# A change to a kernel

A Trainium2 kernel in raw Bass. Each change is traced through the code before it is run; then its result is given, and at the end why.

## The inputs

From the reference program:

~~~python
D_MODEL = 1024
BATCH = 1
SEQ = 256
DEPTH = 2
GRID_W = 64
CTX_LEN = 256
EPS = 1e-6
ROPE_THETA = 10000.0
F32 = jnp.float32
A_HEADS = 4
A_QK_DIM = 64
A_V_DIM = 2 * A_QK_DIM
A_WIDTH = A_HEADS * A_V_DIM
A_PROJ = 2 * (A_HEADS * 2 * A_QK_DIM) + A_WIDTH
Q_BLOCK = 128
B_HEADS = 8
B_HEAD = 64
B_WIDTH = B_HEADS * B_HEAD
B_DECAY_LORA = 64
B_AAA_LORA = 64
B_GATE_LORA = 128
B_GN_EPS = 64e-5
B_PROJ = 3 * B_WIDTH + B_DECAY_LORA + B_AAA_LORA + B_GATE_LORA
C_HEADS = 8
C_HEAD = 64
C_WIDTH = C_HEADS * C_HEAD
C_GROUPS = 2
C_REP = C_HEADS // C_GROUPS
C_STATE = 128
C_CONV = 5
C_CHUNK = 128
C_CONV_DIM = C_WIDTH + 2 * C_GROUPS * C_STATE
C_PROJ = C_WIDTH + C_CONV_DIM + 2 * C_HEADS
D_HEADS = 4
D_KEY = 64
D_VAL = 128
D_WIDTH = D_HEADS * D_VAL
D_GATE_LORA = 16
D_GATE_TAU = 16.0
D_CHUNK = 64
D_PROJ = 2 * D_HEADS * D_KEY + 2 * D_WIDTH + D_GATE_LORA
MLP_HIDDEN = 4 * D_MODEL
EVEN_IN = A_PROJ + B_PROJ
ODD_IN = C_PROJ + D_PROJ
MIX_WIDTH = A_WIDTH + B_WIDTH
def setup_inputs(seed=0):
    out = dict(first_inputs(seed))
    for name, value in second_inputs(seed + 1).items():
        if name != "x":
            out[name + "_2"] = value
    return out
def setup_inputs(seed=0):
    import zlib
    import numpy as np
    out = dict(_drawn_inputs(seed))
    spreads = {}
    factors = {'l0_norm1': 3.296,
     'l0_lam_q1': 4.634,
     'l0_lam_q2': 64.0,
     'l0_lam_k2': 4.171,
     'l0_subln': 10.654,
     'l0_w2_f': 8.0,
     'l0_w2_b': 8.0,
     'l0_a0': 8.0,
     'l0_k_k': 10.434,
     'l0_k_a': 3.922,
     'l0_lnx_w': 7.284,
     'l0_lnx_b': 43.844,
     'l1_conv_b': 6.772,
     'l1_d_skip': 200.0,
     'l1_ssm_norm': 28.752,
     'l1_gk_b_f': 8.0,
     'l1_gk_b_b': 8.0,
     'l1_gla_norm': 43.996,
     'sink_2': 8.0,
     'l0_norm2': 3.631,
     'l1_norm2': 5.185,
     'l1_dt_bias_f': 26.616,
     'l1_dt_bias_b': 29.624,
     'l1_a_log_b': 26.816,
     'l1_a_log_f': 8.0}
    for name, (base, spread) in spreads.items():
        noise = np.random.default_rng([zlib.crc32(name.encode()), seed]).standard_normal(out[name].shape)
        drawn = base * np.exp(spread * noise) if base else spread * noise
        out[name] = __import__('jax').numpy.asarray(drawn.astype(out[name].dtype))
    for name, factor in factors.items():
        out[name] = (out[name] * factor).astype(out[name].dtype)
    return out
~~~

## The kernel

This version passes the check below. Parts that the changes do not touch are left out, as marked.

~~~python
from contextlib import ExitStack
import numpy as np
import concourse.bass as bass
from concourse import mybir
F32 = mybir.dt.float32
F32R = mybir.dt.float32r
I32 = mybir.dt.int32
ALU = mybir.AluOpType
ACT = mybir.ActivationFunctionType
AX_X = mybir.AxisListType.X
P = 128
D = 1024
KT = D // P
LAT = 256
TOK = 512
CH = 128
NCH = TOK // CH
# ... lines 18 to 42 left out
def first_constants():
# ... lines 44 to 51 left out
    for n, (strict, incl) in enumerate(((j < i, j <= i), (j > i, j >= i))):
# ... lines 53 to 75 left out
def second_constants():
# ... lines 77 to 80 left out
    for n, m in enumerate((np.cos(ang), np.sin(ang))):
# ... lines 82 to 85 left out
    for n, m in enumerate((np.cos(ang), -np.sin(ang))):
# ... lines 87 to 108 left out
     ("g_pre_ffn_2", 16), ("g_post_ffn_2", 16)],
]
COL = {}
for _n, _tile in enumerate(ROWS):
    _r = 0
    for _name, _count in _tile:
# ... lines 115 to 121 stand in the diff
    def sem(self, what):
        s = self.nc.alloc_semaphore(f"{self.name}_{what}")
# ... lines 124 to 130 stand in the diff
        self.gpsimd, self.sync = self.block.gpsimd, self.block.sync
        return self
    def __exit__(self, *failed):
        self.block.__exit__(*failed)
        if failed[0]:
            return
# ... lines 137 to 140 left out
        self.net.cleared = self.sems
class Chain:
    def __init__(self, engine, sem):
        self.engine, self.sem, self.n = engine, sem, 0
    def __call__(self, step):
        self.n += 1
        step.then_inc(self.sem, 1)
        self.engine.wait_ge(self.sem, self.n)
# ... lines 149 to 166 left out
class Net:
    def __init__(self, nc, ctx, ins, out):
# ... lines 169 to 175 left out
        self.XT = sb("XT", [P, KT, TOK])
        self.HT = sb("HT", [P, KT, TOK])
        self.PT = sb("PT", [P, 32, TOK])
        self.OT = sb("OT", [P, KT, TOK])
# ... lines 180 to 187 left out
        self.DER = sb("DER", [P, 40])
# ... lines 189 to 198 left out
        self.SC = sb("SC", [P, 7900])
        self.HR, self.OR = (self.rounded(name, [P, KT, TOK]) for name in ("HT", "OT"))
        self.PR = self.rounded("PT", [P, 32, TOK])
        self.RINGR = self.rounded("RING", [P, SLOTS, KT * SW])
        self.SCR = self.rounded("SC", [P, 2 * KT * SW])
# ... lines 204 to 229 left out
def load_stage(net, first_weights):
    nc, ins = net.nc, net.ins
    rows = net.SC[:, 0:3 * P].rearrange("p (g m) -> p g m", m=P)
    tokens = net.PT[:, 0:2 * NCH, :].rearrange("p t m -> p (t m)").rearrange("p (t d) -> p t d", d=D)
    with Stage(net, "load") as st:
# ... lines 235 to 237 left out
        own = st.sem("dve_own")
        lam_exp, lam_sums, act_own = st.sem("lam_exp"), st.sem("lam_sums"), st.sem("act_own")
# ... lines 240 to 256 left out
        def _(act):
            n = 0
            for g, tile in enumerate(ROWS):
# ... lines 260 to 267 left out
            link = Chain(act, act_own)
            act.wait_ge(cols_ready, 3)
            for n, name in enumerate(("c", "c_ctx")):
# ... lines 271 to 274 left out
        def _(pool):
# ... lines 276 to 279 left out
            for n, name in enumerate(("l1_dt_bias_f", "l1_dt_bias_b", "l1_a_log_f", "l1_a_log_b",
                                      "l1_d_skip")):
                small.append((net.HEADROW[:, 8 * n:8 * n + 8], ins[name].partition_broadcast(P)))
            small.append((net.SINKROW[:, :], ins["sink_2"].rearrange("a b -> (a b)").partition_broadcast(P)))
            for n, name in enumerate(("l0_lam_q1", "l0_lam_k1", "l0_lam_q2", "l0_lam_k2")):
                small.append((net.LAMROW[:, n, :], ins[name].partition_broadcast(P)))
            for into, of in small:
                pool.dma_start(into, of).then_inc(smalls_in, 16)
# ... lines 288 to 295 left out
        def _(pe):
# ... lines 297 to 299 left out
            for g, tile in enumerate(ROWS):
# ... lines 301 to 312 left out
        def _(dve):
            link = Chain(dve, own)
            for g, tile in enumerate(ROWS):
# ... lines 316 to 323 left out
            nc.vector.tensor_scalar(net.DER[:, 0:14], mu, 0.5, None, ALU.mult)
            nc.vector.tensor_scalar(net.DER[:, 14:28], mu, -1.0, 1.0, ALU.mult, ALU.add)
            k_a = net.PAR[:, COL["l0_k_a"]:COL["l0_k_a"] + 4]
            nc.vector.tensor_scalar(net.DER[:, 28:32], k_a, -1.0, 1.0, ALU.mult, ALU.add)
            nc.vector.tensor_scalar(net.DER[:, 32:33], net.par("l0_subln"), 1.0 - LAM_INIT, None, ALU.mult)
# ... lines 329 to 334 left out
            nc.vector.tensor_reduce(net.LAM[:, 0:2], lam[:, :, 0, :], AX_X, ALU.add).then_inc(lam_sums, 1)
# ... lines 336 to 338 left out
def feed(net, sp, w, used, following, straight=False):
# ... lines 340 to 383 left out
def high_on_act(net, act, w, sems, x=None, take=None, straight=False):
# ... lines 385 to 403 left out
def low_on_dve(net, dve, w, sems, x=None, take=None, straight=False):
# ... lines 405 to 422 left out
def product_on_pe(net, pe, w, sems, x, widths, tile_free, straight=False):
# ... lines 424 to 454 left out
def modulation_stage(net, layer, w, following):
# ... lines 456 to 458 left out
    rows = net.SC[0:4, 0:SLOTS * SW].rearrange("p (s m) -> p s m", m=SW)
    with Stage(net, f"mod{layer}") as st:
        own, c_split, high_ready, split_ready = (st.sem("dve_own"), st.sem("c_split"), st.sem("high_ready"),
# ... lines 462 to 466 left out
        def _(sp):
            feed(net, sp, w, lambda i, s: (split_ready, SLOTS * i + s + 1), following)
# ... lines 469 to 518 left out
        def _(dve):
            link = Chain(dve, own)
# ... lines 521 to 533 left out
            link(nc.vector.tensor_tensor(net.MOD[:, :, :], columns_at,
                                         net.PAR[:, bias:bias + 48].unsqueeze(2).to_broadcast([P, 48, 2]), ALU.add))
            for h in range(2):
                gain = COL[f"l{layer}_norm{h + 1}"]
                link(nc.vector.scalar_tensor_tensor(net.AFF[:, h], net.MOD[:, 24 * h + 8:24 * h + 16, :], 1.0,
                                                    net.PAR[:, gain:gain + 8].unsqueeze(2).to_broadcast([P, KT, 2]),
                                                    ALU.add, ALU.mult))
        net.spent(w)
def ada_stage(net, layer, half, n):
    nc, square = net.nc, net.PT
    with Stage(net, f"ada{layer}{half}") as st:
        squared, summed, scaled = st.sem("squared"), st.sem("summed"), st.sem("scaled")
        rstd_ready, act_own = st.sem("rstd_ready"), st.sem("act_own")
        total, rstd = net.ps[0][:, 0:n], net.SC[:, 0:n]
        parts = [(0, 0)] + ([(1, LAT)] if n > LAT else [])
        @st.scalar
        def _(act):
            for t in range(KT):
                act.activation(square[:, t, 0:n], net.XT[:, t, 0:n], ACT.Square).then_inc(squared, 1)
            inverse_roots(act, Chain(act, act_own), rstd_ready, [(summed, 1, rstd, total, 1.0 / D, net.eps(EPS))])
            for t in range(KT):
                act.wait_ge(scaled, t + 1)
                for j, at in parts:
                    act.activation(net.HT[:, t, at:at + LAT], net.HT[:, t, at:at + LAT], ACT.Identity,
                                   bias=net.MOD[:, 24 * half + t, j:j + 1])
        @st.tensor
        def _(pe):
            for t in range(KT):
                pe.wait_ge(squared, t + 1)
                last = nc.tensor.matmul(total, net.const(C_ONES), square[:, t, 0:n], start=(t == 0), stop=(t == KT - 1))
            last.then_inc(summed, 1)
        @st.vector
        def _(dve):
            dve.wait_ge(rstd_ready, 1)
            for t in range(KT):
                for j, at in parts:
                    last = nc.vector.scalar_tensor_tensor(net.HT[:, t, at:at + LAT], net.XT[:, t, at:at + LAT],
                                                          net.AFF[:, half, t, j:j + 1], rstd[:, at:at + LAT],
                                                          ALU.mult, ALU.mult)
                last.then_inc(scaled, 1)
def project_stage(net, name, w, x, widths, dst, following, straight=False, dst_tile=lambda n: n):
# ... lines 575 to 578 left out
        def _(sp):
            feed(net, sp, w, lambda i, s: (sems.used[1], SLOTS * i + s + 1), following, straight)
        @st.tensor
        def _(pe):
            product_on_pe(net, pe, w, sems, x, widths, tile_free, straight)
        @st.scalar
        def _(act):
            for m in range(2):
                act.sem_inc(tile_free[m], SLOTS)
            def take(i, s, m):
                n = widths(i, s)
                act.wait_ge(sems.used[m], SLOTS * i + s + 1)
                act.activation(dst[:, dst_tile(2 * (SLOTS * i + s) + m), 0:n], net.ps[2 * s + m][:, 0:n],
                               ACT.Copy).then_inc(tile_free[m], 1)
            high_on_act(net, act, w, sems, x, take, straight)
        @st.vector
        def _(dve):
            low_on_dve(net, dve, w, sems, x, straight=straight)
# ... lines 597 to 603 left out
        def _(sp):
            feed(net, sp, w, lambda i, s: (sems.used[1], SLOTS * i + s + 1), following)
        @st.tensor
        def _(pe):
            product_on_pe(net, pe, w, sems, x, lambda i, s: n, raised)
        @st.scalar
        def _(act):
            for m in range(2):
                act.sem_inc(raised[m], SLOTS)
            def take(i, s, m):
                act.wait_ge(sems.used[m], SLOTS * i + s + 1)
                act.activation(hidden.whole[:, 2 * (SLOTS * i + s) + m, :], net.ps[2 * s + m][:, 0:n],
                               ACT.Relu).then_inc(raised[m], 1)
            high_on_act(net, act, w, sems, x, take)
# ... lines 618 to 635 left out
        def _(sp):
            feed(net, sp, w, lambda i, s: (sems.used[1], SLOTS * i + s + 1), following)
        @st.tensor
        def _(pe):
            product_on_pe(net, pe, w, sems, x, lambda i, s: n, tile_free)
        @st.scalar
        def _(act):
            high_on_act(net, act, w, sems, x)
        @st.vector
        def _(dve):
            for m in range(2):
                dve.sem_inc(tile_free[m], SLOTS)
            def take(i, s, m):
                dve.wait_ge(sems.used[m], SLOTS * i + s + 1)
                add_gated(net, 2 * (SLOTS * i + s) + m, net.ps[2 * s + m], 16, n)
            low_on_dve(net, dve, w, sems, x, take)
        net.spent(w)
def add_gated(net, tile, bank, gate, n):
    for j, at in ((0, 0), (1, LAT))[:n // LAT]:
        into = net.XT[:, tile, at:at + LAT]
        step = net.nc.vector.scalar_tensor_tensor(into, bank[:, at:at + LAT], net.MOD[:, gate + tile, j:j + 1], into,
                                                  ALU.mult, ALU.add)
# ... lines 658 to 664 left out
        def _(sp):
            feed(net, sp, w, lambda i, s: (sems.used[1], SLOTS * i + s + 1), following)
        @st.tensor
        def _(pe):
            deep_on_pe(net, pe, w, sems, x, n, tile_free)
        @st.scalar
        def _(act):
            high_on_act(net, act, w, sems)
        @st.vector
        def _(dve):
            for m in range(2):
                dve.sem_inc(tile_free[m], across)
            def take_last(i, s, m):
                if s % w.depth == w.depth - 1:
                    dve.wait_ge(sems.used[m], SLOTS * i + s + 1)
                    group = s // w.depth
                    take(2 * (across * i + group) + m, net.ps[2 * group + m]).then_inc(tile_free[m], 1)
            low_on_dve(net, dve, w, sems, take=take_last)
# ... lines 683 to 686 left out
        def _(sp):
            for s in range(w.first()):
                net.fetch(sp, w, 0, s)
def diff_prepare_stage(net):
    nc = net.nc
    values = net.SC[:, 0:2048].rearrange("p (t m) -> p t m", m=512)
    part = net.SC[:, 2048:2048 + 2 * LAT].rearrange("p (b m) -> p b m", m=LAT)
    with Stage(net, "diff_prepare") as st:
        rotated, added, turned, own = st.sem("rotated"), st.sem("added"), st.sem("turned"), st.sem("dve_own")
# ... lines 696 to 708 left out
        def _(act):
            for t in range(NCH):
                act.wait_ge(turned, t + 1)
                act.activation(values[:, t, :], net.ps[4 + t][:, :], ACT.Copy)
        @st.vector
        def _(dve):
            link = Chain(dve, own)
            for t in range(8):
                dve.wait_ge(rotated, t + 1)
                x = net.PT[:, t, 0:LAT]
                nc.vector.tensor_tensor(part[:, t % 2], net.ps[t % 4][:, 0:LAT], net.const(C_SINA, LAT),
                                        ALU.mult).then_inc(added, 1)
                link(nc.vector.tensor_tensor(x, x, net.const(C_COSA, LAT), ALU.mult))
                dve.wait_ge(added, t + 1)
# ... lines 723 to 728 stand in the diff
    mixed_t = net.SC[:, 5120:6144].rearrange("p (b k) -> p b k", b=2)
    stat = net.SC[:, 6144:6144 + 8 * 16].rearrange("p (u n) -> p u n", n=8)
    units = [(h, q) for h in range(4) for q in range(NCH)]
    first_key = lambda q: 0 if q < 2 else 2
    scale = 64 ** -0.5
    with Stage(net, "diff_attention") as st:
# ... lines 735 to 740 stand in the diff
                h, q = units[u]
                if u >= 2:
                    pe.wait_ge(exp_ready, 2 * (u - 1))
                k0 = first_key(q) * P
                for m in range(2):
                    rows = slice(64 * m, 64 * m + 64)
                    last = nc.tensor.matmul(net.ps[2 * (u % 2) + m][:, k0:TOK], net.PT[rows, h, P * q:P * q + P],
                                            net.PT[rows, 4 + h, k0:TOK], start=True, stop=True)
# ... lines 749 to 751 left out
            for u, (h, q) in enumerate(units):
# ... lines 753 to 770 left out
        def _(act):
            def exps(u):
# ... lines 773 to 776 left out
                for m in range(2):
                    act.activation(prob[:, u % 2, m, k0:TOK], net.ps[2 * (u % 2) + m][:, k0:TOK], ACT.Exp,
# ... lines 779 to 782 left out
            for u, (h, q) in enumerate(units):
# ... lines 784 to 787 left out
                act.activation(mixed_t[:, u % 2, k0:TOK], net.ps[4 + u % 2][:, k0:TOK],
# ... lines 789 to 792 left out
        def _(dve):
            link = Chain(dve, own)
            def maxima(u):
                k0 = first_key(units[u][1]) * P
                dve.wait_ge(scored, u + 1)
                for m in range(2):
                    link(nc.vector.reduce_max(stat[:, u, m:m + 1], net.ps[2 * (u % 2) + m][:, k0:TOK], AX_X))
# ... lines 800 to 803 left out
            for u, (h, q) in enumerate(units):
# ... lines 805 to 808 left out
                link(nc.vector.tensor_scalar(prob[:, u % 2, 1, k0:TOK], prob[:, u % 2, 1, k0:TOK],
# ... lines 810 to 812 left out
                nc.vector.scalar_tensor_tensor(mixed[:, u % 2, k0:TOK], prob[:, u % 2, 0, k0:TOK], stat[:, u, 4:5],
                                               prob[:, u % 2, 1, k0:TOK], ALU.mult, ALU.add).then_inc(mixed_ready, 1)
# ... lines 815 to 821 left out
def inverse_roots(act, own, ready, steps):
    for n, (sem, value, into, of, scale, eps) in enumerate(steps):
        act.wait_ge(sem, value)
        step = act.activation(into, of, ACT.Ln, scale=scale, bias=eps)
        if n + 1 < len(steps):
            step.then_inc(own.sem, 1)
            own.n += 1
    own(step)
    for _, _, into, _, _, _ in steps:
        act.activation(into, into, ACT.Exp, scale=-0.5).then_inc(ready, 1)
def group_norm_stage(net, name, groups, n, eps, adds=()):
    nc = net.nc
    with Stage(net, name) as st:
        squared, summed, rstd_ready = st.sem("squared"), st.sem("summed"), st.sem("rstd_ready")
        own, act_own = st.sem("dve_own"), st.sem("act_own")
        steps = [t for g in groups for t in zip(g[0], g[3])]
        @st.scalar
        def _(act):
            link = Chain(act, act_own)
            for src, square in steps:
                act.activation(square, src, ACT.Square).then_inc(squared, 1)
            inverse_roots(act, link, rstd_ready, [(summed, g + 1, squares[0], net.ps[g % 8][:, 0:n],
                                                   1.0 / (P * len(srcs)), net.eps(eps))
                                                  for g, (srcs, _, _, squares) in enumerate(groups)])
        @st.tensor
        def _(pe):
            at = 0
            for g, (srcs, _, _, squares) in enumerate(groups):
                for k, square in enumerate(squares):
                    at += 1
                    pe.wait_ge(squared, at)
                    last = nc.tensor.matmul(net.ps[g % 8][:, 0:n], net.const(C_ONES), square,
                                            start=(k == 0), stop=(k == len(squares) - 1))
                last.then_inc(summed, 1)
        @st.vector
        def _(dve):
            link = Chain(dve, own)
            for g, (srcs, dsts, gains, squares) in enumerate(groups):
                dve.wait_ge(rstd_ready, g + 1)
                for src, dst, gain in zip(srcs, dsts, gains):
                    last = nc.vector.scalar_tensor_tensor(dst, src, gain, squares[0], ALU.mult, ALU.mult)
                if adds:
                    link(last)
                for dst, x in zip(dsts, adds):
                    nc.vector.tensor_tensor(x, x, dst, ALU.add)
def rwkv_prepare_stage(net):
    nc = net.nc
# ... lines 869 to 904 stand in the diff
            for t in range(4):
                k = net.PT[:, k0 + t, :]
                dve.wait_ge(root_ready, t + 1)
                link(nc.vector.scalar_tensor_tensor(kk[:, t, :], k, net.par("l0_k_k", t), norm[:, t], ALU.mult, ALU.mult))
                dve.wait_ge(a_ready, t + 1)
                link(nc.vector.tensor_scalar(norm[:, t], b[:, t, :], net.par("l0_k_a", t), net.DER[:, 28 + t:29 + t],
                                             ALU.mult, ALU.add))
                link(nc.vector.tensor_tensor(k, k, norm[:, t], ALU.mult))
                link(nc.vector.tensor_tensor(b[:, t, :], b[:, t, :], kk[:, t, :], ALU.mult))
# ... lines 914 to 920 stand in the diff
            act.activation(net.PT[0:64, lora, :], net.PT[0:64, lora, :], ACT.Tanh).then_inc(tanh_ready, 1)
            act.activation(net.PT[:, gate, :], net.PT[:, gate, :], ACT.Sigmoid)
            for t in range(4):
                act.wait_ge(a_summed, t + 1)
                act.activation(b[:, t, :], net.ps[t][:, :], ACT.Sigmoid, bias=net.par("l0_a0", t)).then_inc(a_ready, 1)
            inverse_roots(act, link, root_ready, [(floor_ready, t + 1, norm[:, t], norm[:, t], 1.0, 0.0)
# ... lines 927 to 933 stand in the diff
            for t in range(4):
                pe.wait_ge(squared, t + 1)
                nc.tensor.matmul(net.ps[4 + t][:, :], net.const(C_BLK), square[:, t], start=True,
                                 stop=True).then_inc(normed, 1)
class RwkvMemory:
    def __init__(self, net):
# ... lines 940 to 942 left out
        self.kk, self.b = chunks(net.HT[:, 4:8, :]), chunks(net.PT[:, 26:30, :])
        self.kr = flat(net.PT[:, 0:8, :], 4096).rearrange("p (t c n m) -> p t c n m", t=4, c=NCH, n=2)
        self.bd, self.kd = chunks(net.PT[:, 8:12, :]), chunks(net.HT[:, 0:4, :])
        self.sig, self.cum = (net.SC[:, n:n + 2048].rearrange("p (t c m) -> p t c m", t=4, c=NCH) for n in (0, 2048))
        self.vtok = net.SC[:, 4096:6144].rearrange("p (c m) -> p c m", m=512)
        self.state = net.SC[:, 6144:6656].rearrange("p (t m) -> p t m", m=P)
        self.rhs, self.minus_u = net.SC[:, 6656:7168], net.SC[:, 7168:7680]
        small = net.SC[:, 7680:7680 + 64].rearrange("p (n t c) -> p n t c", n=4, t=4)
# ... lines 951 to 953 left out
        self.grams = [place.rearrange("p (h m) -> p h m", m=512) for place in (ring[:, 0:4096], net.SC[:, 0:4096])]
# ... lines 955 to 959 left out
def rwkv_decay_stage(net, d):
# ... lines 961 to 964 left out
    with Stage(net, f"rwkv_decay{d}") as st:
        summed, gated, cum_ready, exped, own = (st.sem("summed"), st.sem("gated"), st.sem("cum_ready"),
                                                st.sem("exped"), st.sem("dve_own"))
        turned, carry_ready = st.sem("turned"), st.sem("carry_ready")
        @st.tensor
        def _(pe):
            for t in range(4):
                nc.tensor.matmul(net.ps[t][:, :], net.LORA[0:64, d, P * t:P * t + P], net.PT[0:64, 24, :],
                                 start=True, stop=True).then_inc(summed, 1)
            if d == 0:
                for c in range(NCH):
                    for t in range(4):
                        last = nc.tensor.transpose(net.ps[4 + c][:, P * t:P * t + P], mem.v[:, t, c, :],
                                                   net.const(C_IDENT))
                    last.then_inc(turned, 1)
# ... lines 980 to 999 left out
        def _(dve):
            link = Chain(dve, own)
            ones = net.const(C_ONES)
            for t in range(4):
                dve.wait_ge(gated, t + 1)
                for c in range(NCH):
                    into, of = mem.cum[:, t, c, :], mem.sig[:, t, c, :]
                    if d:
                        into, of = into[:, ::-1], of[:, ::-1]
                    last = nc.vector.tensor_tensor_scan(into, ones, of, 0.0, ALU.mult, ALU.add)
# ... lines 1010 to 1017 left out
            for j in range(3):
                c, after = order[j], order[j + 1]
                link(nc.vector.tensor_tensor(mem.carry[:, :, j], mem.end[:, :, c], mem.mid[:, :, c], ALU.subtract))
                step = nc.vector.tensor_tensor(mem.carry[:, :, j], mem.carry[:, :, j], mem.mid[:, :, after], ALU.add)
# ... lines 1022 to 1029 left out
def rwkv_chunks_stage(net, d):
# ... lines 1031 to 1040 left out
    with Stage(net, f"rwkv_chunks{d}") as st:
# ... lines 1042 to 1049 left out
        own = st.sem("dve_own")
        @st.tensor
        def _(pe):
# ... lines 1053 to 1064 left out
            for j, c in enumerate(order):
# ... lines 1066 to 1125 left out
                if j < 3:
                    pe.wait_ge(tok_copied, 2 * (j + 1))
                    for h in EVEN_ODD:
                        t, rows = head(h)
                        into, v = net.ps[6][rows, 64 * t:64 * t + 64], slice(64 * h, 64 * h + 64)
                        nc.tensor.matmul(into, mem.ktok[:, v], mem.vtok[:, c, v], start=True, stop=False)
                        last = nc.tensor.matmul(into, mem.btok[:, v], mem.minus_u[:, v], start=False, stop=True)
                    last.then_inc(state_summed, 1)
                for h in range(8):
                    t, rows = head(h)
                    into, v = net.ps[7][rows, P * t:P * t + P], slice(64 * h, 64 * h + 64)
# ... lines 1137 to 1139 left out
                    nc.tensor.matmul(into, mem.vtok[:, c, v], gram[:, h, 384:512], start=(j == 0), stop=False)
                    last = nc.tensor.matmul(into, mem.minus_u[:, v], gram[:, h, 128:256], start=False, stop=True)
# ... lines 1142 to 1157 left out
        def _(act):
            for j in range(NCH):
# ... lines 1160 to 1171 left out
                if j < 3:
                    for n, (bank, part) in enumerate(((net.ps[4], mem.btok), (net.ps[5], mem.ktok))):
# ... lines 1174 to 1178 left out
        def _(dve):
            link = Chain(dve, own)
# ... lines 1181 to 1197 left out
            for j, c in enumerate(order):
# ... lines 1199 to 1211 left out
                if j < 3:
# ... lines 1213 to 1215 left out
                    sums = net.ps[6][:, 0:256].rearrange("p (t m) -> p t m", m=64)
# ... lines 1217 to 1221 left out
                    for o in (0, 64):
                        block = mem.state[o:o + 64, :, o:o + 64]
                        link(nc.vector.tensor_tensor(block, block, sums[o:o + 64], ALU.add))
# ... lines 1225 to 1228 left out
                else:
                    nc.vector.tensor_tensor(mem.out[:, :, c, :], mem.out[:, :, c, :], four(net.ps[7]),
                                            ALU.add).then_inc(out_taken, 1)
def rwkv_finish_stage(net):
# ... lines 1233 to 1238 left out
    with Stage(net, "rwkv_finish") as st:
# ... lines 1240 to 1242 left out
        root_ready, own, act_own = st.sem("root_ready"), st.sem("dve_own"), st.sem("act_own")
        bonus_used = st.sem("bonus_used")
        @st.gpsimd
        def _(pool):
            pool.tensor_tensor(rk[:, :, :], r, k, ALU.mult).then_inc(rk_ready, 1)
# ... lines 1248 to 1264 left out
        def _(act):
            link = Chain(act, act_own)
# ... lines 1267 to 1275 left out
        def _(dve):
            link = Chain(dve, own)
            for t in range(4):
                dve.wait_ge(mean_ready, t + 1)
                nc.vector.scalar_tensor_tensor(y[:, t, :], net.ps[t][:, :], -1.0 / 64, y[:, t, :], ALU.mult,
                                               ALU.add).then_inc(centred, 1)
            dve.wait_ge(squared, 4)
            for t in range(4):
                dve.wait_ge(root_ready, t + 1)
                link(nc.vector.tensor_tensor(y[:, t, :], y[:, t, :], rstd[:, t, :], ALU.mult))
                link(nc.vector.tensor_scalar(y[:, t, :], y[:, t, :], net.par("l0_lnx_w", t), net.par("l0_lnx_b", t),
                                             ALU.mult, ALU.add))
                dve.wait_ge(bonus_ready, t + 1)
                link(nc.vector.tensor_tensor(rstd[:, t, :], net.ps[t][:, :], v[:, t, :], ALU.mult))
                link(nc.vector.tensor_tensor(y[:, t, :], y[:, t, :], rstd[:, t, :], ALU.add))
                dve.wait_ge(gate_ready, t + 1)
                link(nc.vector.tensor_tensor(y[:, t, :], y[:, t, :], net.ps[4 + t][:, :], ALU.mult))
def odd_projection(w):
# ... lines 1294 to 1296 left out
    return (Weights(3, 0, lambda i, s: views[SLOTS * i + s]),
            lambda i, s: LAT if SLOTS * i + s in latents_only else TOK)
class SsdMemory:
    def __init__(self, net):
        sc = net.SC
# ... lines 1302 to 1305 left out
        self.acc = sc[:, 1600:2624].rearrange("p (b m) -> p b m", m=TOK)
# ... lines 1307 to 1311 left out
        ht = net.HT[:, :, :].rearrange("p t m -> p (t m)")
# ... lines 1313 to 1316 left out
def ssd_steps_stage(net):
    nc, mem = net.nc, SsdMemory(net)
    with Stage(net, "ssd_steps") as st:
        dt_raw, down_ready, own, act_own = st.sem("dt_raw"), st.sem("down_ready"), st.sem("dve_own"), st.sem("act_own")
# ... lines 1321 to 1326 left out
        def _(pe):
            for c in range(NCH):
                for kt in range(KT):
                    last = nc.tensor.matmul(net.ps[0][:, 16 * c:16 * c + 16], net.HT[:, kt, CH * c:CH * c + CH],
                                            net.WDG[:, kt, 0:16], start=(kt == 0), stop=(kt == KT - 1))
            last.then_inc(dt_raw, 1)
            for kt in range(KT):
                last = nc.tensor.matmul(net.ps[1][0:16, :], net.WDG[:, kt, 16:32], net.HT[:, kt, :],
# ... lines 1335 to 1344 left out
        def _(act):
            act.activation(mem.e_a, net.HEADROW[:, 16:32], ACT.Exp).then_inc(e_a_ready, 1)
            act.wait_ge(abs_ready, 1)
            act.activation(mem.e, mem.e, ACT.Exp, scale=-1.0).then_inc(e_ready, 1)
            act.wait_ge(down_ready, 1)
            act.activation(mem.gate_down, net.ps[1][0:16, :], ACT.Copy)
            act.wait_ge(cum_ready, 1)
            for into, of in ((mem.e_cum, mem.cum), (mem.e_tot, mem.tot), (mem.to_end, mem.to_end)):
                act.activation(into, of, ACT.Exp)
# ... lines 1354 to 1378 left out
def ssd_conv_stage(net):
    nc, mem = net.nc, SsdMemory(net)
    with Stage(net, "ssd_conv") as st:
        summed, silu_ready, turned, own = st.sem("summed"), st.sem("silu_ready"), st.sem("turned"), st.sem("dve_own")
        @st.vector
        def _(dve):
            link = Chain(dve, own)
            for t in range(8):
# ... lines 1387 to 1393 left out
                for k in (0, 1, 3, 4):
                    o = k - 2
                    to, of = slice(max(0, -o), LAT - max(0, o)), slice(max(0, o), LAT - max(0, -o))
# ... lines 1397 to 1412 left out
        def _(pe):
            pe.wait_ge(silu_ready, 6)
            for c in range(NCH):
                for n, (first, count) in enumerate(((4, 4), (8, 2))):
                    for t in range(count):
                        last = nc.tensor.transpose(net.ps[2 * c + n][:, P * t:P * t + P],
                                                   net.PT[:, first + t, CH * c:CH * c + CH], net.const(C_IDENT))
                    last.then_inc(turned, 1)
def ssd_scan_stage(net):
# ... lines 1422 to 1426 left out
    with Stage(net, "ssd_scan") as st:
# ... lines 1428 to 1432 left out
        served, served_used, own = st.sem("served"), st.sem("served_used"), st.sem("dve_own")
# ... lines 1434 to 1478 left out
        def _(pool):
            for c in range(2):
                for d in range(2):
                    pool.tensor_tensor(heads(mem.xdt[:, c, d, :]), heads(mem.xtok[:, c, :]),
                                       wide(mem.dt[:, c, 8 * d:8 * d + 8]), ALU.mult).then_inc(xdt_ready, 1)
        @st.scalar
        def _(act):
            for c in range(2):
                act.wait_ge(row_used, 4 * (c + 1))
                act.activation(mem.att[:, c], mem.att[:, c], ACT.Exp).then_inc(exp_ready, 1)
        @st.vector
        def _(dve):
# ... lines 1491 to 1500 left out
            for n, (d, c) in enumerate(updates):
# ... lines 1502 to 1508 left out
                else:
# ... lines 1510 to 1514 left out
                    nc.vector.tensor_tensor(mem.state[:, d, :], mem.state[:, d, :], net.ps[6 + d][:, :],
                                            ALU.add).then_inc(state_ready, 1)
                    to = serves[n][1]
                    dve.wait_ge(served, n - 1)
                    into = mem.y[:, to, :] if n < 4 else mem.part
# ... lines 1520 to 1542 left out
def ssd_gate_stage(net):
    nc, mem = net.nc, SsdMemory(net)
    with Stage(net, "ssd_gate") as st:
        turned, z_ready, own = st.sem("turned"), st.sem("z_ready"), st.sem("dve_own")
        @st.tensor
        def _(pe):
            for t in range(4):
                for c in range(2):
                    last = nc.tensor.transpose(net.ps[t][:, P * c:P * c + P], mem.y[:, c, P * t:P * t + P],
                                               net.const(C_IDENT))
                last.then_inc(turned, 1)
        @st.scalar
        def _(act):
            act.activation(net.PT[:, 0:4, 0:LAT], net.PT[:, 0:4, 0:LAT], ACT.Silu).then_inc(z_ready, 1)
        @st.vector
        def _(dve):
            link = Chain(dve, own)
            dve.wait_ge(z_ready, 1)
            for t in range(4):
                dve.wait_ge(turned, t + 1)
                link(nc.vector.scalar_tensor_tensor(net.OT[:, t, 0:LAT], net.PT[:, 4 + t, 0:LAT], net.DSKIP[:, t:t + 1],
                                                    net.ps[t][:, 0:LAT], ALU.mult, ALU.add))
                link(nc.vector.tensor_tensor(net.OT[:, t, 0:LAT], net.OT[:, t, 0:LAT], net.PT[:, t, 0:LAT], ALU.mult))
# ... lines 1566 to 1586 left out
def gla_gates_stage(net):
# ... lines 1588 to 1590 left out
    with Stage(net, "gla_gates") as st:
        gate_raw, low_ready, log_ready, turned = (st.sem("gate_raw"), st.sem("low_ready"), st.sem("log_ready"),
                                                  st.sem("turned"))
        own, act_own, shifted, exped = st.sem("dve_own"), st.sem("act_own"), st.sem("shifted"), st.sem("exped")
# ... lines 1595 to 1606 left out
        def _(act):
# ... lines 1608 to 1620 left out
            for d in range(2):
                qh, kh = ((64, 0), (0, 64))[d]
                lat = mem.shift[:, d, :, 0:2, :]
                act.wait_ge(shifted, 4 * d + 1)
# ... lines 1625 to 1627 left out
                act.wait_ge(shifted, 4 * d + 2)
# ... lines 1629 to 1631 left out
                act.wait_ge(shifted, 4 * d + 3)
# ... lines 1633 to 1635 left out
                act.wait_ge(shifted, 4 * d + 4)
                act.activation(mem.e_end[:, d], mem.e_end[:, d], ACT.Exp, scale=tau)
        @st.vector
        def _(dve):
            link = Chain(dve, own)
            ones = net.const(C_ONES)
            for d in range(2):
                for t in range(2):
                    dve.wait_ge(gate_raw, 2 * d + t + 1)
                    dve.wait_ge(act_own, 2 * d + t + 1)
# ... lines 1646 to 1651 left out
            for d in range(2):
                for t in range(2):
                    for c in range(NCH):
                        into, of = mem.cum[:, d, t, c, :], mem.low[:, d, t, CH * c:CH * c + CH]
                        if d:
                            into, of = into[:, ::-1], of[:, ::-1]
# ... lines 1658 to 1660 left out
            for d in range(2):
# ... lines 1662 to 1671 left out
                step.then_inc(shifted, 1)
                dve.wait_ge(exped, 6 * d + 2)
                for t in range(2):
# ... lines 1675 to 1679 left out
                    link(step) if t == 0 else step.then_inc(shifted, 1)
                dve.wait_ge(exped, 6 * d + 4)
                for t in range(2):
# ... lines 1683 to 1688 left out
                    link(step) if t == 0 else step.then_inc(shifted, 1)
                nc.vector.tensor_copy(mem.e_end[:, d], cum[:, :, :, end]).then_inc(shifted, 1)
# ... lines 1691 to 1695 left out
def gla_scan_stage(net):
# ... lines 1697 to 1701 left out
    with Stage(net, "gla_scan") as st:
# ... lines 1703 to 1705 left out
        y_ready, own = st.sem("y_ready"), st.sem("dve_own")
        @st.tensor
        def _(pe):
# ... lines 1709 to 1738 left out
            for h in range(4):
                t, rows = head(h)
                for c in range(2):
                    into = net.ps[4 + h][:, P * c:P * c + P]
# ... lines 1743 to 1750 left out
        def _(pool):
            pool.memset(mem.att, 0.0).then_inc(zeroed, 1)
        @st.scalar
        def _(act):
            for n in range(len(updates)):
                act.wait_ge(turned, n + 1)
                if n >= 2:
                    act.wait_ge(state_summed, n - 1)
                act.activation(mem.ktok[:, n % 2, :], net.ps[2 + n % 2][:, 0:256], ACT.Copy).then_inc(ktok_ready, 1)
        @st.vector
        def _(dve):
            link = Chain(dve, own)
            dve.wait_ge(zeroed, 1)
            for n, (d, c) in enumerate(units):
                tri = net.const((C_LE, C_GE)[d]).unsqueeze(1).to_broadcast([P, 2, P])
                whole, rest = ((slice(0, 64), slice(64, 128)), (slice(64, 128), slice(0, 64)))[d]
                for odd in range(2):
                    dve.wait_ge(att_raw, 2 * n + 2)
                    raw = net.ps[odd][:, 0:256].rearrange("p (h m) -> p h m", m=P)
                    into = mem.att[:, d, c, odd::2, :]
                    nc.vector.tensor_tensor(into[whole], raw[whole], tri[whole], ALU.mult).then_inc(att_ready, 1)
# ... lines 1772 to 1774 left out
            for n, (d, c, to) in enumerate(updates):
                sums = net.ps[2 + n % 2][:, 256:512].rearrange("p (t m) -> p t m", m=P)
                dve.wait_ge(state_summed, n + 1)
                if n < 2:
                    into = mem.state[:, d, 1 - d]
                    last = nc.vector.tensor_copy(into, sums)
                else:
                    into = mem.state[:, d, to]
# ... lines 1783 to 1794 left out
        def _(dve):
            for a, b in pairs:
                net.nc.vector.tensor_tensor(a, a, b, ALU.mult)
# ... lines 1798 to 1812 left out
def second_load_stage(net):
# ... lines 1814 to 1816 left out
    with Stage(net, "second_load") as st:
        const_in, memory_in, where_in, turned = (st.sem("const_in"), st.sem("memory_in"), st.sem("where_in"),
                                                 st.sem("turned"))
        own, reduced, sin_ready = st.sem("dve_own"), st.sem("reduced"), st.sem("sin_ready")
        @st.sync
        def _(sp):
            sp.dma_start(where, net.ins["positions_2"][0].partition_broadcast(P)).then_inc(where_in, 16)
            sp.dma_start(net.CONST[:, C_OVER:C_OVER + N_CONST2], net.ins["const_2"]).then_inc(const_in, 16)
            sp.dma_start(rows, net.ins["mem_2"][0].rearrange("(a p) d -> p a d", p=P)).then_inc(memory_in, 16)
        @st.tensor
        def _(pe):
            pe.wait_ge(memory_in, 16)
            for f in range(KT):
                for a in range(2):
                    last = nc.tensor.transpose(net.ps[f][:, P * a:P * a + P], rows[:, a, P * f:P * f + P],
                                               net.const(C_IDENT))
                last.then_inc(turned, 1)
        @st.scalar
        def _(act):
            for f in range(KT):
                act.wait_ge(turned, f + 1)
                act.activation(mem.memory[:, f, :], net.ps[f][:, 0:LAT], ACT.Copy)
            act.wait_ge(reduced, 2)
            act.activation(mem.sin, mem.angle, ACT.Sin)
            act.activation(mem.cos, mem.angle, ACT.Sin, scale=0.5).then_inc(sin_ready, 1)
# ... lines 1842 to 1861 left out
def second_prepare_stage(net, layer):
    nc, mem = net.nc, SecondMemory(net)
    with Stage(net, f"second_prepare{layer}") as st:
        rotated, added, turned, own = st.sem("rotated"), st.sem("added"), st.sem("turned"), st.sem("dve_own")
# ... lines 1866 to 1878 left out
        def _(act):
            for a in range(2):
                act.wait_ge(turned, a + 1)
                act.activation(mem.vtok[:, a, :], net.ps[4 + a][:, 0:P], ACT.Copy)
                act.activation(mem.mem_vtok[:, a, :], net.ps[4 + a][:, P:3 * P], ACT.Copy)
# ... lines 1884 to 1932 left out
def second_attention_stage(net, layer):
# ... lines 1934 to 1947 left out
    with Stage(net, f"attention{layer}") as st:
# ... lines 1949 to 1952 left out
        out_taken, own = st.sem("out_taken"), st.sem("dve_own")
# ... lines 1954 to 2053 left out
        def _(sp):
            feed(net, sp, w, lambda i, s: (sems.used[1], SLOTS * i + s + 1), following)
# ... lines 2056 to 2070 left out
        def _(act):
            for m in range(2):
                act.sem_inc(gate_free[m], 2)
            def take(i, s, m):
                if s % 2 == 0:
                    act.wait_ge(sems.used[m], SLOTS * i + s + 1)
                    act.activation(hidden.whole[:, 4 * i + s + m, :], net.ps[2 * s + m][:, 0:LAT],
                                   ACT.Silu).then_inc(gate_free[m], 1)
            high_on_act(net, act, w, sems, x, take)
# ... lines 2080 to 2103 left out
        def _(pe):
            for a in range(2):
                for f in range(KT):
                    last = nc.tensor.transpose(net.ps[2 * a + f // 4][:, P * (f % 4):P * (f % 4) + P],
                                               net.XT[:, f, P * a:P * a + P], net.const(C_IDENT))
                    if f % 4 == 3:
                        last.then_inc(turned, 1)
        @st.vector
        def _(dve):
            for n in range(4):
                dve.wait_ge(turned, n + 1)
                nc.vector.tensor_copy(rows[:, n // 2, 512 * (n % 2):512 * (n % 2) + 512], net.ps[n][:, :]).then_inc(copied, 1)
        @st.sync
        def _(sp):
            for a in range(2):
                sp.wait_ge(copied, 2 * (a + 1))
                sp.dma_start(net.out[0, P * a:P * a + P, :], rows[:, a, :]).then_inc(stored, 16)
            sp.wait_ge(stored, 32)
def program(nc, ins, out):
    with ExitStack() as ctx:
        net = Net(nc, ctx, ins, out)
# ... lines 2125 to 2138 left out
        HT, PT, OT = net.HT[:, :, :], net.PT[:, :, :], net.OT[:, :, :]
# ... lines 2140 to 2230 left out
~~~

## The check

Each version is built for the chip and then run in the instruction-level simulator with its race detector on. The run must end, and the outputs must be finite and agree with the reference within bounds. A version can fail by a data race, a semaphore race, a deadlock, NaN or inf, wrong values, a read of memory that it has not written, or a refusal by the build. The simulator fills memory that was never written with NaN and refuses most reads of bytes that still belong to an earlier tile. The race detector takes semaphore waits and drains, with what follows from them, as order. Queue order serves between TensorE's matmuls and transposes, except in the row-tile case below; on another engine it does not order a compute instruction's write after an earlier compute instruction's read, whatever the distance. It also counts as data races, when nothing orders them, two engines on one PSUM bank and 32-partition quadrant, reads included; two matmuls from different row tiles of one tiling mode into one bank and quadrant; and two Pool instructions in which different Q7 cores both read or both write the same 16 partitions, the cores being counted from each operand's start partition. A wait on an engine's compute instruction covers its earlier compute instructions. Most reads of SBUF or PSUM bytes last written under another tensor's name are refused, padding included.

## Change 1, to the kernel above

~~~diff
--- before.py
+++ after.py
@@ -115,7 +115,6 @@
         COL[_name] = P * _n + _r
         _r += _count
     assert _r <= P
-STAGES = ["start"]
 class Stage:
     def __init__(self, net, name):
         self.net, self.nc, self.name, self.sems = net, net.nc, name, []
@@ -124,7 +123,6 @@
         self.sems.append(s)
         return s
     def __enter__(self):
-        STAGES.append(self.name)
         self.block = self.nc.Block(name=self.name, no_gpsimd_drain=True)
         self.block.__enter__()
         self.scalar, self.vector, self.tensor = self.block.scalar, self.block.vector, self.block.tensor
@@ -723,6 +721,7 @@
                 link(nc.vector.tensor_tensor(x, x, part[:, t % 2], ALU.add))
 def diff_attention_stage(net):
     nc = net.nc
+    near = [net.HT[:, t, :] for t in range(KT)] + [net.PT[:, t, :] for t in range(26, 32)]
     values = net.SC[:, 0:2048].rearrange("p (t m) -> p t m", m=512)
     prob = net.SC[:, 2048:4096].rearrange("p (b m k) -> p b m k", b=2, m=2)
     mixed = net.SC[:, 4096:5120].rearrange("p (b k) -> p b k", b=2)
@@ -735,6 +734,22 @@
         scored, max_ready, exp_ready = st.sem("scored"), st.sem("max_ready"), st.sem("exp_ready")
         mixed_ready, turned, turned_copied = st.sem("mixed_ready"), st.sem("turned"), st.sem("turned_copied")
         out_ready, out_taken, own = st.sem("out_ready"), st.sem("out_taken"), st.sem("dve_own")
+        near_ready, pool_own = st.sem("near_ready"), st.sem("pool_own")
+        @st.gpsimd
+        def _(pool):
+            link = Chain(pool, pool_own)
+            by_part = lambda v: v.rearrange("p (s m) -> p s m", m=LAT)
+            for t, sums in enumerate(near):
+                f = net.PT[:, 12 + t, :]
+                of, into = by_part(f), by_part(sums)
+                pool.tensor_tensor(into[:, :, 1:LAT - 1], of[:, :, 0:LAT - 2], of[:, :, 2:LAT],
+                                   ALU.add).then_inc(near_ready, 1)
+                pool.tensor_copy(into[:, :, 0:1], of[:, :, 1:2]).then_inc(near_ready, 1)
+                pool.tensor_copy(into[:, :, LAT - 1:LAT], of[:, :, LAT - 2:LAT - 1]).then_inc(near_ready, 1)
+                pool.wait_ge(near_ready, 3 * (t + 1))
+                link(pool.tensor_scalar(f, f, net.DER[:, 14 + t:15 + t], None, ALU.mult))
+                link(pool.tensor_scalar(sums, sums, net.DER[:, t:t + 1], None, ALU.mult))
+                pool.tensor_tensor(f, f, sums, ALU.add)
         @st.tensor
         def _(pe):
             def score(u):
@@ -869,36 +884,16 @@
     r0, k0, lora, gate = 12, 16, 24, 25
     kk = net.HT[:, 4:8, :]
     b = net.PT[:, 26:30, :]
-    near = net.SC[:, 0:7 * TOK].rearrange("p (t m) -> p t m", m=TOK)
     square = net.SC[:, 3584:3584 + 2048].rearrange("p (t m) -> p t m", m=TOK)
     norm = net.SC[:, 5632:5632 + 2048].rearrange("p (t m) -> p t m", m=TOK)
     with Stage(net, "rwkv_prepare") as st:
-        near_ready, shifted, own = st.sem("near_ready"), st.sem("shifted"), st.sem("dve_own")
-        act_own = st.sem("act_own")
+        own, act_own = st.sem("dve_own"), st.sem("act_own")
         tanh_ready, a_summed, a_ready = st.sem("tanh_ready"), st.sem("a_summed"), st.sem("a_ready")
         squared, normed, floor_ready, root_ready = (st.sem("squared"), st.sem("normed"), st.sem("floor_ready"),
                                                     st.sem("root_ready"))
-        @st.gpsimd
-        def _(pool):
-            for lot in range(2):
-                if lot:
-                    pool.wait_ge(shifted, 7)
-                f = net.PT[:, r0 + 7 * lot:r0 + 7 * lot + 7, :].rearrange("p t (s m) -> p (t s) m", m=LAT)
-                s = near[:, :, :].rearrange("p t (s m) -> p (t s) m", m=LAT)
-                pool.tensor_tensor(s[:, :, 1:LAT - 1], f[:, :, 0:LAT - 2], f[:, :, 2:LAT], ALU.add).then_inc(near_ready, 1)
-                pool.tensor_copy(s[:, :, 0:1], f[:, :, 1:2]).then_inc(near_ready, 1)
-                pool.tensor_copy(s[:, :, LAT - 1:LAT], f[:, :, LAT - 2:LAT - 1]).then_inc(near_ready, 1)
         @st.vector
         def _(dve):
             link = Chain(dve, own)
-            for lot in range(2):
-                dve.wait_ge(near_ready, 3 * (lot + 1))
-                for t in range(7 * lot, 7 * lot + 7):
-                    f = net.PT[:, r0 + t, :]
-                    link(nc.vector.tensor_scalar(f, f, net.DER[:, 14 + t:15 + t], None, ALU.mult))
-                    nc.vector.scalar_tensor_tensor(f, near[:, t - 7 * lot, :], net.DER[:, t:t + 1], f,
-                                                   ALU.mult, ALU.add).then_inc(shifted, 1)
-            dve.wait_ge(shifted, 14)
             for t in range(4):
                 dve.wait_ge(normed, t + 1)
                 nc.vector.tensor_scalar(norm[:, t], net.ps[4 + t][:, :], 1e-24, None, ALU.max).then_inc(floor_ready, 1)
@@ -914,7 +909,6 @@
         @st.scalar
         def _(act):
             link = Chain(act, act_own)
-            act.wait_ge(shifted, 14)
             for t in range(4):
                 act.activation(square[:, t], net.PT[:, k0 + t, :], ACT.Square,
                                scale=net.par("l0_k_k", t)).then_inc(squared, 1)
@@ -927,7 +921,6 @@
                                                   for t in range(4)])
         @st.tensor
         def _(pe):
-            pe.wait_ge(shifted, 14)
             for t in range(4):
                 nc.tensor.matmul(net.ps[t][:, :], net.LORA[64:128, 0, P * t:P * t + P], net.PT[64:128, lora, :],
                                  start=True, stop=True).then_inc(a_summed, 1)
~~~

### Trace

1. The hunks in order.
- Hunks 1 and 2 drop the list `STAGES` and its append; no device memory is touched.
- Hunk 3 defines `near` in `diff_attention_stage`: 14 views of [128, 512], `HT[:, 0..7]` and `PT[:, 26..31]`.
- Hunk 4 adds semaphores `near_ready` and `pool_own` and a GpSimd block that does the token shift in place on `PT[:, 12..25]`, reading `DER[:, 0:28]`.
- Hunk 5 removes from `rwkv_prepare_stage` the old `near` in `SC`, the semaphores `near_ready` and `shifted`, the Pool block, the VectorE shift loop and `dve.wait_ge(shifted, 14)`.
- Hunks 6 and 7 remove the waits on `shifted` from ScalarE and TensorE.

2. `STAGES`. No printed line uses the name after the change. Lines 2125 to 2138 and 2140 to 2230 are left out, so no finding rests on it.

3. Indices. `near` has 8 + 6 = 14 entries, t = 0..13, the old 2 × 7.
- t = 0: f = `PT[:, 12]`, sums = `HT[:, 0]`, `DER` columns 14 and 0.
- t = 7: f = `PT[:, 19]`, sums = `HT[:, 7]`, columns 21 and 7.
- t = 8: f = `PT[:, 20]`, sums = `PT[:, 26]`, columns 22 and 8.
- t = 13: f = `PT[:, 25]`, sums = `PT[:, 31]`, columns 27 and 13.
`PT` has 32 tiles, so 31 is in bounds. The sources 12..25 and the scratch 26..31 are disjoint. EVEN_IN = 1536 + 1792 = 3328 = 26 × 128, so the projection fills tiles 0..25 and the scratch holds no projected column.

4. Who writes before the first read? In each 256-wide half of `sums`, the add writes columns 1..254 and the copies write 0 and 255. All 512 columns are written under the names `HT` or `PT` before `pool.tensor_scalar(sums, sums, ...)` reads them under the same name. `DER[:, 0:28]` is written in `load_stage`. Whether the projection writes `PT` under the name `PR` is decided in left-out lines; the old Pool block read the same tiles under `PT`, and the read has only moved one or more stages earlier, still after the projection.

5. Arithmetic. Old: f = f·DER[14+t], then f = near·DER[t] + f. New: f = f·DER[14+t], sums = sums·DER[t], f = f + sums. The neighbour sums are taken before f is scaled in both versions, and the edges are the same copies. The values agree to fp32 rounding.

6. Legality. Every operand is fp32 in SBUF, starting at partition 0 with 128 partitions; none is in PSUM, which GpSimd cannot touch. The printed code already issues `pool.tensor_tensor`, and the removed block issued `pool.tensor_copy`. `pool.tensor_scalar` with a [128, 1] pointer scalar is new; the Trainium skill does not say whether GpSimd takes that form. A refusal is possible, but nothing printed shows one. All operands start at partition 0, so each Q7 core keeps its own 16 partitions and the cross-core rule is not triggered.

7. Pool ordering inside trip 0. The three writes to `HT[:, 0]` touch disjoint columns, only read f, and raise `near_ready` to 3. `pool.wait_ge(near_ready, 3)` then orders the in-place write of f after those reads. The first `link` raises `pool_own` to 1 and waits; the second raises it to 2 and waits. The final `pool.tensor_tensor(f, f, sums, ALU.add)` reads f and sums, both covered by those waits.

8. Across trips. Does the unlinked final add collide with trip 1? It reads `HT[:, 0]` and `PT[:, 12]` and writes `PT[:, 12]`. Trip 1 reads `PT[:, 13]` and writes `HT[:, 1]`; `by_part` keeps the shifts inside one tile. At t = 8 the pairs are `PT[:, 19]`, `HT[:, 7]` against `PT[:, 20]`, `PT[:, 26]`, again disjoint. The wait for 6 in trip 1 covers the earlier Pool instructions as well, so the final adds of trips 0..12 are covered by a later wait.

9. Semaphore counts. `near_ready` is awaited at 3, 6, ..., 42. No increment of trip t+1 is issued before the wait of trip t passes, so each value can be met only by its own three increments. `pool_own` runs 1..28, each increment followed by its wait. Pool waits on nothing from another engine, so no cycle forms.

10. Other engines in `diff_attention_stage`. The printed TensorE lines read `PT[rows, h]` and `PT[rows, 4 + h]`, tiles 0..7. `values`, `prob`, `mixed`, `mixed_t` and `stat` lie in `SC`. None meets `HT` or `PT[:, 12..31]`. The line that stores the attention output (815 to 821) is left out. `rwkv_prepare_stage` rewrites `kk` = `HT[:, 4:8]` and `b` = `PT[:, 26:30]` before reading them, so the leftover scratch is harmless there.

11. The last trip. At t = 13 the final instruction is `pool.tensor_tensor(f, f, sums, ALU.add)`, which writes `PT[:, 25]` and reads `PT[:, 31]`. It has no `then_inc`, and no Pool instruction with an awaited increment follows it. What orders it before the next stage? The stage opens with `self.nc.Block(name=self.name, no_gpsimd_drain=True)`, so the block's exit does not drain GpSimd. The Trainium skill, "PSUM — Partial Sum Buffer", states that a sequencer instruction waits only for dispatch of earlier instructions, so a barrier without a drain does not signal completion of an instruction that nobody has waited for. The printed Pool compute in other stages fits this: `rk_ready`, `xdt_ready`, `zeroed` and the old `near_ready` all end in an increment. Lines 137 to 140 of `__exit__` are left out.

12. The removed waits. Formerly `shifted` reaching 14 guarded VectorE, ScalarE and TensorE, and the last writer of `PT[:, 25]` was VectorE. All three waits are gone. In `rwkv_prepare_stage`, `gate` = 25, and `act.activation(net.PT[:, gate, :], net.PT[:, gate, :], ACT.Sigmoid)` reads and overwrites tile 25 with no wait before it. That is a read and a write against the Pool write of step 11, with neither a wait nor a GpSimd drain between them. Tile 24 (`lora`) and tiles 16..19 depend on the stage boundary passing on Pool's own waits (39 and 42 for the late trips), which cover trips 0..12 but not the last add.

13. Weighing. The indices, the values and the in-loop ordering close. A build refusal of the Pool `tensor_scalar` would come first but is not shown by any printed line. The fault that the printed lines show is the last Pool add on `PT[:, 25]`: unsignalled, undrained, and followed by the ScalarE Sigmoid on the same bytes. The detector needs a wait or a drain whatever the timing, so the forecast is a data race on `PT[:, 25]`.

Verdict before the run: it fails with a data race (chance of passing: 27 in 100).

### Result

The version failed with a data race.

~~~text
RaceCondition: Single-core race (core 0)
READ(PT_51) without proper synchronization with prior op WRITE(PT_51) which is Pool instruction #114, but this READ is only synchronized with Pool instructions through #113.
Prior Instruction I-1958 :  PL TensorTensor wait:S[diff_attention_pool_own]>=28 out=[dt.float32@PT_51_set+12800:[[16384, 128], [1, 512]]] in=[dt.float32@PT_51_set+12800:[[16384, 128], [1, 512]], dt.float32@PT_51_set+15872:[[16384, 128], [1, 512]]] op=AluOpType.add 
Current Instruction I-2656 : ACT Activation out=[dt.float32@PT_51_set+12800:[[16384, 128], [1, 512]]] in=[dt.float32@PT_51_set+12800:[[16384, 128], [1, 512]], 0, 1, 0] func=ActivationFunctionType.Sigmoid 
~~~

## Trying a fix

Steps 11 and 12 found this fault. Pool instruction #114 is the add of trip t = 13; offset 12800 = 25 × 512 is `PT[:, 25]`, and 15872 is `PT[:, 31]`. The `pool_own` wait at 28 covers Pool only through #113, leaving the Sigmoid's read unordered.

~~~diff
--- before.py
+++ after.py
@@ -750,5 +750,5 @@
                 link(pool.tensor_scalar(f, f, net.DER[:, 14 + t:15 + t], None, ALU.mult))
                 link(pool.tensor_scalar(sums, sums, net.DER[:, t:t + 1], None, ALU.mult))
-                pool.tensor_tensor(f, f, sums, ALU.add)
+                link(pool.tensor_tensor(f, f, sums, ALU.add))
         @st.tensor
         def _(pe):
~~~

The last add now raises `pool_own` to 42, and Pool waits for 42 before it leaves the stage, so the boundary that already carried order through #113 carries #114 too. Counts run 1 to 42, each awaited before the next increment, and no other engine is waited on, so no cycle forms. The message's named failure is a race, so the build accepted the Pool operations. The remaining risk is a later fault that this one hid, perhaps in left-out lines. Chance of passing: 93 in 100.

The patched version passed the check.

The run confirms that the awaited increment closes the race and that the check finds no second fault; the patched version was not run on a chip. The patch cures the fault with more order than needed: the adds of trips 0..12 were already covered by the next trip's `near_ready` wait. An increment and a wait on the last add alone would have closed the race. The hunk that removes `STAGES` was not tested alone.

## Why change 1 failed

By the check's rule only waits and drains order two engines, and `no_gpsimd_drain=True` leaves Pool covered only as far as a wait, on Pool or on another engine, or an explicit drain covers it. Before the change VectorE wrote tile 25 last and `act.wait_ge(shifted, 14)` protected the Sigmoid. A chip is exposed too (not run): the Trainium skill, "PSUM — Partial Sum Buffer", states that sequencer instructions wait for dispatch only, so ScalarE may read values lacking the neighbour sums.

The trace in hindsight. Steps 11 and 12 decided it, naming the add and the Sigmoid on tile 25. Step 12's "cover trips 0..12 but not the last add" is true of the waits for 39 and 42, though it leaves out Pool's latest wait, on `pool_own`, which also covers trip 13's scalings. Step 11 rested on left-out lines of `__exit__`; the message bears out that the boundary carries Pool's waits without a drain. Steps 2, 4 and 10 also rested on left-out lines; the patched version keeps those lines and passes, so `STAGES`, the name `PT` and the attention output are no fault under the check. Step 6's doubt is settled: the build accepts `pool.tensor_scalar` with a pointer scalar.

To carry over. When in-place work moves to GpSimd in a stage opened with `no_gpsimd_drain=True` and the consumers' waits are removed, check that the last Pool instruction carries an increment that is awaited before the stage ends, or that an explicit drain of GpSimd follows it there.
